# A change to a kernel

A Trainium2 kernel in raw Bass. Each change is traced through the code before it is run; then its result is given, and at the end why.

## The inputs

From the reference program:

~~~python
D_MODEL = 1024
BATCH = 1
SEQ = 256
DEPTH = 1
DEC_BATCH = 8
DEC_SEQ = 4
PAST_LEN = 2048
PAGE_SIZE = 128
MIX_DIM = D_MODEL
RWKV_DIM = MIX_DIM // 2
HEAD_DIM = 64
RWKV_HEADS = RWKV_DIM // HEAD_DIM
CONV_DIM = MIX_DIM - RWKV_DIM
CONV_WIDTH = 31
DECAY_LORA = 64
AAA_LORA = 64
GATE_LORA = 128
VRES_LORA = 32
SHIFT_DIM = 3 * RWKV_DIM + DECAY_LORA + AAA_LORA + GATE_LORA
PROJ_DIM = SHIFT_DIM + 2 * CONV_DIM
N_EXPERTS = 32
TOP_K = 4
D_FF = D_MODEL
SWIGLU_LIMIT = 7.0
SWIGLU_ALPHA = 1.702
EXPERT_BLOCK = 128
LN_EPS = 1e-5
GN_EPS = 64e-5
DEEPNORM_ALPHA = (2 * DEPTH) ** 0.25
DEEPNORM_BETA = (8 * DEPTH) ** -0.25
kernel_name = "rwkv7_conformer_conv_moe_deepnorm_adaln_step"
~~~

The reference program's inputs, by name, type and shape:

~~~text
x_prompt: float32 [1, 256, 1024]
x_sample: float32 [8, 4, 1024]
state_wkv: float32 [1, 8, 8, 64, 64]
state_shift: float32 [1, 8, 1792]
state_conv: float32 [1, 8, 30, 512]
c_prompt: float32 [1, 1024]
c_sample: float32 [8, 1024]
w_in: float32 [1, 1024, 2816]
tm_mu: float32 [1, 1792]
w0: float32 [1, 512]
w2: float32 [1, 64, 512]
a0: float32 [1, 512]
a2: float32 [1, 64, 512]
g2: float32 [1, 128, 512]
v0: float32 [0, 512]
v1: float32 [0, 512, 32]
v2: float32 [0, 32, 512]
k_k: float32 [1, 512]
k_a: float32 [1, 512]
r_k: float32 [1, 8, 64]
lnx_g: float32 [1, 512]
lnx_b: float32 [1, 512]
conv_w: float32 [1, 31, 512]
conv_b: float32 [1, 512]
conv_ln_g: float32 [1, 512]
conv_ln_b: float32 [1, 512]
w_out: float32 [1, 1024, 1024]
ada_w: float32 [1, 1024, 6144]
ada_b: float32 [1, 6144]
ln1_g: float32 [1, 1024]
ln1_b: float32 [1, 1024]
ln2_g: float32 [1, 1024]
ln2_b: float32 [1, 1024]
router_w: float32 [1, 1024, 32]
router_b: float32 [1, 32]
w_gu: float32 [1, 32, 1024, 2048]
b_gu: float32 [1, 32, 2048]
w_dn: float32 [1, 32, 1024, 1024]
b_dn: float32 [1, 32, 1024]
~~~

## The kernel

This version passes the check below. Parts that the changes do not touch are left out, as marked.

~~~python
from contextlib import ExitStack
import concourse.bass as bass
from concourse import mybir
F32 = mybir.dt.float32
I32 = mybir.dt.int32
U32 = mybir.dt.uint32
ALU = mybir.AluOpType
ACT = mybir.ActivationFunctionType
AX = mybir.AxisListType.X
P = 128
D = 1024
KD = D // P
NPR = 256
NB, NT = 8, 4
NS = NB * NT
N = NPR + NS
TILES = [(0, P), (P, P), (NPR, NS)]
H, HD = 8, 64
CH = 4
SH = 14
ZB = 22
EXT = 1 + NPR + NB * (1 + NT)
TAPS = 31
PC = TAPS - 1 + NPR
SC = TAPS - 1 + NT
UW = PC + NB * SC
L = 32
E = 32
FF = D
C = 64
MAXIT = E + (N * 4) // (C + 1)
END_BANKS = [0, 3, 4, 5, 6, 7]
VECTOR_SUM = (0, 1)
ALPHA = 2.0 ** 0.25
C0 = 0.6065306597126334
SHIFT_ORDER = [4, 5, 6, 7, 12, 13, 0, 1, 2, 3, 8, 9, 10, 11]
Z_K, Z_LORA, Z_R = CH, CH + 2, 2 * CH + 2
POOL_CH = 2
WB = 6
NORM_STEPS = [("stats", 0), ("stats", 1), ("factors", 0), ("stats", 2), ("factors", 1), ("out", 0), ("factors", 2),
              ("out", 1), ("out", 2)]
LN_EPS, GN_EPS = 1e-5, 64e-5
LIMIT, SWI = 7.0, 1.702
def columns(*widths):
    at, table = 0, {}
    for name, width in widths:
        table[name] = at
        at += width
    return table, at
PAR, NPAR = columns(("mu", SH), ("w0", CH), ("a0", CH), ("kk", CH), ("ka", CH), ("rk", CH), ("lg", CH), ("lb", CH),
                    ("cw", CH * TAPS), ("cb", CH), ("cg", CH), ("cbt", CH), ("adab", 2 * KD))
CST, NCST = columns(("ident", P), ("tri", 2 * P), ("low", P), ("tri_s", 2 * NS), ("low_s", NS), ("scan", N),
                    ("head", P), ("c512", P), ("sel", P + NS), ("before", P), ("ones", P),
                    ("slot", C), ("bmask", NB), ("item", MAXIT + 1))
def rounds(t):
    return 4 if t < 2 else 1
SLOTS = 10
FIRST = 4
PER_LOOP = 5
PEELED = E % PER_LOOP
FILLS = 6 * PER_LOOP // SLOTS
def place(j, c):
    p = FIRST + 6 * j + c
    return p % SLOTS, p // SLOTS + (p % SLOTS >= FIRST)
def psum_units():
# ... lines 66 to 75 left out
            if m < rounds(t):
                names += [f"NT{t}_{m}_{g}" for g in range(2)]
            names += [f"TT{t}_{m}_{g}" for g in range(2)]
        names += [f"W{t}", f"ZA{t}", f"ZV{t}"]
        if t < 2:
            for q in range(4):
                names += [f"U{t}_{q}_0", f"U{t}_{q}_1", f"Y{t}_{q}_0", f"Y{t}_{q}_1", f"S{t}_{q}"]
        else:
            names += ["cv", "UY0", "UY1", "Us"] + [f"Ss{b}" for b in range(CH)]
        names += [f"Y{t}"]
    names += [f"gm{b}" for b in range(CH)] + [f"gv{b}" for b in range(CH)]
    names += [f"{x}_{t}_{j}" for x in ("g1", "mix") for t in range(3) for j in range(2) if (x, t) != ("g1", 1)]
    for t in range(3):
        names += [f"{x}_{t}_{j}" for x in ("sc2", "sh2") for j in range(2)] if t != 1 else []
        names += [f"hT{t}_{j}" for j in range(2)] + [f"lg{t}"]
    names += ["rank0", "rank1", "rank2", "count", "gt0", "gt1", "gt2"]
    table = {n: (i % 7, i // 7) for i, n in enumerate(names)}
    table.update(row0=(7, 0), row1=(7, 1))
    return table
class Counted:
    def __init__(self, eng, step):
        self.eng, self.step, self.n = eng, step, {}
    def __call__(self, ins, sem=None, wait=True):
        sem = self.step if sem is None else sem
        self.n[sem.name] = self.n.get(sem.name, 0) + 1
        ins.then_inc(sem, 1)
        if wait:
            self.eng.wait_ge(sem, self.n[sem.name])
def build(nc, io):
    unit = psum_units()
    with ExitStack() as ctx:
        def sem(name):
            return ctx.enter_context(nc.semaphore(name))
        arena = ctx.enter_context(nc.sbuf_tensor("arena", [P, 53000], F32))
        cumi = ctx.enter_context(nc.sbuf_tensor("cumi", [P, E + 1], I32))
        item_i = ctx.enter_context(nc.sbuf_tensor("item_i", [P, MAXIT + 1], I32))
        top_i = ctx.enter_context(nc.sbuf_tensor("top_i", [P, 3, 8], U32))
        slot_i = ctx.enter_context(nc.sbuf_tensor("slot_i", [P, 12], U32))
        ps = ctx.enter_context(nc.psum_tensor("ps", [P, 8, 512], F32))
        y_dram = nc.dram_tensor("y_slots", (MAXIT * C, D), F32, kind="Internal").ap()
        res_dram = nc.dram_tensor("residual", (3, P, D), F32, kind="Internal").ap()
        gate2_dram = nc.dram_tensor("gate2_rows", (9, 2, 512), F32, kind="Internal").ap()
        def at(off, *shape):
            n = 1
            for s in shape:
                n *= s
            a = arena[:, off:off + n]
            if len(shape) == 2:
                a = a.rearrange("p (a b) -> p a b", a=shape[0])
            if len(shape) == 3:
                a = a.rearrange("p (a b c) -> p a b c", a=shape[0], b=shape[1])
            return a
        W = CH * N
# ... lines 129 to 132 left out
        o += NPAR
        cst = at(o, NCST)
        o += NCST
        h2 = at(o, 3, D)
        o += 3 * D
        gslot = at(o, 3, E)
        o += 3 * E
        gates = at(o, 3, 4)
        o += 12
        gT = at(o, N)
        o += N
        small = at(o, 400)
        o += 400
        moe0 = o
# ... lines 147 to 149 left out
        o += 4 * P
        pick = at(o, 3, C)
        o += 3 * C
        sel_e = at(o, C)
        o += C
        gateS, sigS, linS, actS, yS = [at(o + 512 * i, 512) for i in range(5)]
        actT = at(o + 2560, 4, P)
        gS = at(40960 + NPAR + CST["tri"], 512)
        item_m, item_f = at(o, MAXIT + 1, E), at(o + 2048, MAXIT + 1)
        assert o + 3072 <= 53000
# ... lines 160 to 168 left out
        AR = at(25216, CH, 2, N)
# ... lines 170 to 186 left out
        ada_buf = [at(32768 + i * 4096, KD, 512) for i in range(2)]
        ada_first = ada_buf + [at(16640 + i * 4096, KD, 512) for i in range(2)]
        win_buf = [at(25216 + i * 1024, KD, P) for i in range(WB)]
        w_out = at(32768, KD, D)
        lora = at(moe0 + 512, 2, 512)
        shift_in = at(moe0, SH, NB)
        shift_out = at(moe0 + 6144, SH, 9)
        cvr = at(MK0 + 3072, N)
        omk = small[:, 0:CH]
        xin, lnp, xa, tA = at(0, 3, D), at(3072, 2, D), at(5120, 3, D), at(moe0 + 2304, 2, D)
        oh, mk, lgt, Gd, ohs = at(11264, 12, E), at(11648, 3, E), at(11744, 3, E), at(11840, 3, E), at(moe0 + 2 * FF, 12, E)
        rw, rb, h2T = at(12288, KD, E), at(12544, E), at(moe0, KD, N)
        stats = small[:, 320:356].rearrange("p (t a b) -> p t a b", t=3, a=2)
        mv, rstd, nmr = small[:, 356:362].rearrange("p (t a) -> p t a", t=3), small[:, 362:365], small[:, 365:368]
        top_v, idxf, esum = small[:, 20:28], small[:, 28:36], small[:, 40:41]
        e4 = small[:, 236:248].rearrange("p (t k) -> p t k", t=3)
        cnt, npf, npt, cumf = small[:, 48:80], small[:, 80:112], small[:, 112:144], small[:, 144:177]
        sidx, slotv = small[:, 180:192], small[:, 192:288]
        yg, fr = at(0, 12, D), at(36352, 3, D)
        fx, fg, fln, bdn = at(24576, 3, D), at(27648, 2, D), at(30720, 2, D), at(32768, D)
        dgate = at(34816, 12, P)
        def c_(name, w, n=P, p0=0):
            return cst[p0:p0 + n, CST[name]:CST[name] + w]
        def p_(name, i):
            return par[:, PAR[name] + i:PAR[name] + i + 1]
        ident = c_("ident", P)
        def smp(a):
            return a.rearrange("p (b t) -> p b t", b=NB)
        filled = [sem(f"bank{b}_filled") for b in range(8)]
        emptied = [sem(f"bank{b}_emptied") for b in range(8)]
        (conv_rest_done, cond_in, sum_ready, norm_ready, normed, dgate_ready, prod_done, router_in, zero_ready, ring_free, var_ready, root_ready, params_in, x_in, rows_in, ada_used, states_in, lora_in, wkv_in, wout_in, tail_in, moe_in, csig_ready, cs_ready,
         h_ready, zm_ready, tanh_ready, gsig_ready, u_ready, sq_ready, rk_ready, cum_ready, exp_ready, tilde_ready,
         st_ready, tt0_ready, zr_ready, um_ready, conv_done, ysq_ready, yc_ready, cvc_ready, cvsq_ready, cvn_ready,
         cvsg_ready, cat_ready, x1_ready, h2_ready, delta_ready, e4_ready, mask_ready, gd_ready, shift_ready,
         table_ready, stored, spilled, vstep, astep) = [sem(n) for n in (
             "conv_rest_done cond_in sum_ready norm_ready normed dgate_ready conv_products router_in zero_ready ring_free var_ready root_ready params_in x_in rows_in ada_used states_in lora_in wkv_in wout_in tail_in moe_in csig_ready cs_ready "
             "h_ready zm_ready tanh_ready gsig_ready u_ready sq_ready rk_ready cum_ready exp_ready tilde_ready "
             "st_ready tt0_ready zr_ready um_ready conv_done ysq_ready yc_ready cvc_ready cvsq_ready cvn_ready "
             "cvsg_ready cat_ready x1_ready h2_ready delta_ready e4_ready mask_ready gd_ready shift_ready "
             "table_ready stored spilled vector_step scalar_step").split()]
        first_in = [sem(f"ada_first_in{i}") for i in range(4)]
        ada_in = [sem(f"ada_in{i}") for i in range(2)]
        win_in = [sem(f"win_in{i}") for i in range(WB)]
        chunk_in = [sem(f"place{i}_in") for i in range(SLOTS)]
        (slot_ready, pick_ready, sel_ready, gathered, rows_read, tokens_turned, hTe_ready, gu_done, gate_ready, lin_ready, sig_ready, prod_ready, act_ready,
         act_turned, actT_ready, dn_done, y_out, y_stored, final_in, bias_ready, out_ready, fstep) = [
             sem(n) for n in ("slot_ready pick_ready sel_ready gathered rows_read tokens_turned hTe_ready gu_done gate_ready lin_ready sig_ready "
                              "prod_ready act_ready act_turned actT_ready dn_done y_out y_stored final_in bias_ready "
                              "out_ready final_step").split()]
        rowsg_in = [sem(f"rows_gathered{t}") for t in range(3)]
        def evicted(eng, name):
            b, i = unit[name]
            eng.wait_ge(emptied[b], i + 1)
        def arrived(eng, name):
            b, i = unit[name]
            eng.wait_ge(filled[b], i + 1)
            return ps[:, b, :]
        def read(ins, name):
            ins.then_inc(emptied[unit[name][0]], 1)
            return name
        block = ctx.enter_context(nc.Block())
        @block.sync
        def _(sp):
            sp.dma_start(cT, io["cT"]).then_inc(cond_in, 16)
            def load_ada(n):
                if n < 6:
                    arrived(sp, "first")
                elif n == 9:
                    arrived(sp, "row0")
                else:
                    sp.wait_ge(ada_used, n - 5 - (n > 9))
                sp.dma_start(ada_buf[n % 2], io["ada"][n]).then_inc(ada_in[n % 2], 16)
            for n in range(4):
                sp.dma_start(ada_first[n], io["ada"][n]).then_inc(first_in[n], 16)
                if n == 1:
                    sp.dma_start(cst, io["cst"]).then_inc(params_in, 16)
                    sp.dma_start(par, io["par"]).then_inc(params_in, 16)
            sp.dma_start(hT, io["xT"]).then_inc(x_in, 16)
# ... lines 265 to 282 left out
            for j in range(2):
                sp.dma_start(y_dram[E * C:MAXIT * C, 512 * j:512 * j + 512].rearrange("(p a) n -> p a n", p=64),
                             zero[0:64, :].unsqueeze(1).to_broadcast([64, MAXIT - E, 512])).then_inc(y_stored, 16)
            sp.wait_ge(shift_ready, 2)
            sp.dma_start(io["shift_out"], shift_out).then_inc(stored, 16)
# ... lines 288 to 311 left out
            for i in range(2):
                sp.dma_start(lnp[:, i, :], io["ln"][i:i + 1, :].to_broadcast([P, D])).then_inc(tail_in, 16)
            sp.dma_start(rw, io["rw"]).then_inc(tail_in, 16)
            sp.dma_start(rb[0:1, :], io["rb"]).then_inc(tail_in, 16)
            wg, wd = io["w_gu"], io["w_dn"]
            def load(j, chunks, i=0):
                for c in chunks:
                    s = place(j, c)[0]
                    if c < 4:
                        to, w, n = gu_at[s], wg, 256
                    else:
                        to, w, n = dn_at[s], wd, 512
                    r0 = n * (c % 4)
                    sp.dma_start(to, w[bass.ds(i * PER_LOOP + j, 1), r0:r0 + n, :].rearrange("e (k p) n -> p (e k) n", p=P)
                                 ).then_inc(chunk_in[s], 16)
            def items_through(e):
                return sp.value_load(cumi[0:1, bass.ds(e, 1)], min_val=1, max_val=MAXIT)
# ... lines 329 to 338 left out
            load(1, (0, 1, 3))
            sp.wait_ge(table_ready, 5)
            for n in ("gt0", "gt1", "gt2"):
                arrived(sp, n)
# ... lines 343 to 358 left out
            g2 = gate2_dram.rearrange("c j n -> c (j n)")
            sp.dma_start(fg[:, 0, :], g2[0:1, :].to_broadcast([P, D])).then_inc(final_in, 16)
            for b in range(NB):
                sp.dma_start(fg[NT * b:NT * b + NT, 1, :], g2[1 + b:2 + b, :].to_broadcast([NT, D])).then_inc(final_in, 16)
            for i in range(2):
                sp.dma_start(fln[:, i, :], io["ln"][2 + i:3 + i, :].to_broadcast([P, D])).then_inc(final_in, 16)
            for t, (a, n) in enumerate(TILES):
                sp.wait_ge(out_ready, t + 1)
# ... lines 367 to 369 left out
        def _(pool):
# ... lines 371 to 374 left out
            def windows(k):
                yield (products[:, :, 0:NPR], ue[:, 0:POOL_CH, bass.ds(k, NPR)],
                       taps[:, 0:POOL_CH, bass.ds(k, 1)].to_broadcast([P, POOL_CH, NPR]))
                for c in range(POOL_CH):
                    us = ue[:, c, PC:UW].rearrange("p (b s) -> p b s", b=NB)
                    yield (smp(products[:, c, NPR:N]), us[:, :, bass.ds(k, NT)],
                           taps[:, c, bass.ds(k, 1)].unsqueeze(2).to_broadcast([P, NB, NT]))
# ... lines 382 to 386 left out
            with pool.Fori(0, TAPS) as k:
# ... lines 388 to 392 left out
                pool.wait_ge(conv_done, k + 2)
            pool.wait_ge(table_ready, 5)
            total = pool.value_load(cumi[0:1, E:E + 1], min_val=0, max_val=MAXIT)
            mark = small[:, 314:315]
# ... lines 397 to 411 left out
        def _(pe):
            def open_(name):
                b, i = unit[name]
                if i:
                    pe.wait_ge(emptied[b], i)
                return ps[:, b, :]
            def close(ins, name):
                ins.then_inc(filled[unit[name][0]], 1)
            def mm(out, lhsT, rhs, first=True, last=True):
                return nc.tensor.matmul(out, lhsT, rhs, start=first, stop=last)
            def turn(out, src, n=P):
                return nc.tensor.transpose(out, src, ident[0:n, 0:n])
            pe.wait_ge(cs_ready, 1)
# ... lines 425 to 455 left out
            def project(b):
                q = open_(f"z{b}")
                pe.wait_ge(win_in[b % WB], 16 * (b // WB + 1))
                for k in range(KD):
                    last = mm(q[:, 0:N], win_buf[b % WB][:, k, :], hT[:, k, :], k == 0, k == KD - 1)
                close(last, f"z{b}")
# ... lines 462 to 651 left out
            def picks(p0, t):
                c0, n = (0, P) if t < 2 else (P, NS)
                return c_("sel", P + NS, 9, p0)[:, c0:c0 + n]
            def spread(name, r, j, t):
                close(mm(open_(name)[0:TILES[t][1], :], picks(32 * j, t), rows[32 * j:32 * j + 9, r, :]), name)
# ... lines 657 to 662 left out
            for part, k0 in enumerate((CH, 0)):
                pe.wait_ge(cat_ready, CH * (part + 1))
                for t, (a, n) in enumerate(TILES):
                    for j in range(2):
                        name = f"mix_{t}_{j}"
                        q = ps[:, unit[name][0], :] if part else open_(name)
                        for k in range(k0, k0 + CH):
                            last = mm(q[0:n, :], cat[:, k, a:a + n], w_out[:, k, 512 * j:512 * j + 512],
# ... lines 671 to 674 left out
            for t, (a, n) in enumerate(TILES):
# ... lines 676 to 680 left out
                for j in range(2):
                    pe.wait_ge(h2_ready, 2 * t + j + 1)
                    q = open_(f"hT{t}_{j}")
                    for b in range(4):
                        last = turn(q[:, n * b:n * b + n], h2[0:n, t, 512 * j + P * b:512 * j + P * b + P], n)
                    close(last, f"hT{t}_{j}")
                for j in range(2):
                    evicted(pe, f"hT{t}_{j}")
                q = open_(f"lg{t}")
                for k in range(KD):
                    mm(q[0:n, 0:E], h2T[:, k, a:a + n], rw[:, k, :], k == 0, False)
                close(mm(q[0:n, 0:E], c_("ones", n, 1), rb[0:1, :], False, True), f"lg{t}")
            pe.wait_ge(mask_ready, 3)
            for t, (a, n) in enumerate(TILES):
                q = open_(f"rank{t}")
                for s in range(t):
                    mm(q[0:n, 0:E], c_("ones", n), mk[:, s, :], s == 0, False)
                close(mm(q[0:n, 0:E], c_("before", n, n), mk[0:n, t, :], t == 0, True), f"rank{t}")
            q = open_("count")
            for t, (a, n) in enumerate(TILES):
                last = mm(q[:, 0:E], c_("ones", P, n), mk[0:n, t, :], t == 0, t == 2)
            close(last, "count")
            pe.wait_ge(gd_ready, 3)
            for t, (a, n) in enumerate(TILES):
                close(turn(open_(f"gt{t}")[0:E, 0:n], Gd[0:n, t, :], n), f"gt{t}")
            for name in ("rank0", "rank1", "rank2", "count", "gt0", "gt1", "gt2"):
                evicted(pe, name)
            pe.wait_ge(table_ready, 5)
            pe.wait_ge(moe_in, 16)
            qG, qT, qY, qH = ps[:, 0, :], ps[:, 3, :], ps[:, 4, :], ps[:, 5, :]
            def gather(it):
                pe.wait_ge(pick_ready, it + 1)
                for t, (a, n) in enumerate(TILES):
                    for j in range(2):
                        last = mm(qG[64 * j:64 * j + 64, :], pick[0:n, t, :], h2[0:n, t, 512 * j:512 * j + 512],
                                  t == 0, t == 2)
                last.then_inc(gathered, 1)
            def bias(it):
                pe.wait_ge(gate_ready, it + 1)
                pe.wait_ge(lin_ready, it + 1)
                pe.wait_ge(sel_ready, it + 1)
                for x in range(2):
                    for j in range(2):
                        mm(ps[64 * j:64 * j + 64, 1 + x, :], sel_e[0:E, :],
                           b_gu[0:E, FF * x + 512 * j:FF * x + 512 * j + 512], True, False)
            def turn_tokens(it):
                pe.wait_ge(rows_read, it + 1)
                for b in range(4):
                    last = turn(qH[:, P * b:P * b + P], gS[:, P * b:P * b + P])
                last.then_inc(tokens_turned, 1)
            gather(0)
            bias(0)
            turn_tokens(0)
            def expert(j, i=0):
                e = i * PER_LOOP + j
                first = pe.value_load(cumi[0:1, bass.ds(e, 1)], min_val=0, max_val=MAXIT)
                end = pe.value_load(cumi[0:1, bass.ds(e + 1, 1)], min_val=0, max_val=MAXIT)
                with pe.Fori(first, end) as it:
                    pe.wait_ge(hTe_ready, it + 1)
                    for k in range(KD):
                        s, fills = place(j, k // 2)
                        if k % 2 == 0:
                            pe.wait_ge(chunk_in[s], i * (16 * FILLS) + 16 * fills)
                        for x in range(2):
                            for h in range(2):
                                last = mm(ps[64 * h:64 * h + 64, 1 + x, :], hTe[:, k % 4, C * (k // 4):C * (k // 4) + C],
                                          gu_at[s][:, k % 2, FF * x + 512 * h:FF * x + 512 * h + 512], False, k == KD - 1)
                    last.then_inc(gu_done, 1)
                    gather(it + 1)
                    pe.wait_ge(act_ready, it + 1)
                    for b in range(4):
                        last = turn(qT[:, P * b:P * b + P], actS[:, P * b:P * b + P])
                    last.then_inc(act_turned, 1)
                    bias(it + 1)
                    turn_tokens(it + 1)
                    pe.wait_ge(actT_ready, it + 1)
                    pe.wait_ge(y_out, it + 1)
                    for k in range(KD):
                        s, fills = place(j, 4 + k // 4)
                        if k % 4 == 0:
                            pe.wait_ge(chunk_in[s], i * (16 * FILLS) + 16 * fills)
                        for h in range(2):
                            last = mm(qY[64 * h:64 * h + 64, :], actT[:, k % 4, C * (k // 4):C * (k // 4) + C],
                                      dn_at[s][:, k % 4, 512 * h:512 * h + 512], k == 0, k == KD - 1)
                    last.then_inc(dn_done, 1)
            for j in range(PEELED):
                expert(j)
            with pe.Fori(0, E // PER_LOOP) as i:
                for j in range(PEELED, PEELED + PER_LOOP):
                    expert(j, i)
            total = pe.value_load(cumi[0:1, E:E + 1], min_val=1, max_val=MAXIT)
            pe.wait_ge(y_out, total + 1)
            pe.wait_ge(moe_in, 32)
            for t, (a, n) in enumerate(TILES):
                for j in range(2):
                    last = mm(ps[0:n, END_BANKS[2 * t + j], :], gT[0:E, a:a + n], bdn[0:E, 512 * j:512 * j + 512],
                              True, (t, j) == VECTOR_SUM)
                    if (t, j) == VECTOR_SUM:
                        last.then_inc(bias_ready, 1)
            pe.wait_ge(dgate_ready, 12)
            for t, (a, n) in enumerate(TILES):
                pe.wait_ge(rowsg_in[t], 64)
                for j in range(2):
                    if (t, j) == VECTOR_SUM:
                        continue
                    for k in range(4):
                        last = mm(ps[0:n, END_BANKS[2 * t + j], :], dgate[0:n, 4 * t + k, 0:n],
                                  yg[0:n, 4 * t + k, 512 * j:512 * j + 512], False, k == 3)
                    last.then_inc(sum_ready, 1)
        @block.scalar
        def _(act):
# ... lines 792 to 794 left out
            def root(x):
                roots.append(0)
                act.wait_ge(var_ready, len(roots))
                run(f(x, x, ACT.Sqrt), root_ready, wait=False)
# ... lines 799 to 801 left out
            def keep(p):
                b = SHIFT_ORDER[p]
                q = arrived(act, f"z{p}")
                run(nc.scalar.copy(zs[:, b, 1:1 + NPR], q[:, 0:NPR]), wait=False)
                read(nc.scalar.copy(smp_ext(zs[:, b, 1 + NPR:EXT])[:, :, 1:1 + NT], smp(q[:, NPR:N])), f"z{p}")
            def glu_gate(c):
                u = f"z{SH + 2 * c}"
                read(f(usg[:, c, :], arrived(act, u)[:, 0:N], ACT.Sigmoid), u)
# ... lines 810 to 835 left out
            for t, (a, n) in enumerate(TILES):
# ... lines 837 to 840 left out
                for m in range(1, rounds(t) + 1):
# ... lines 842 to 844 left out
                    for g in range(2):
                        if m < rounds(t):
                            u = f"NT{t}_{m}_{g}"
                            read(nc.scalar.copy(NTb[m % 2][0:n, g, :], arrived(act, u)[0:n, 0:CH * n]), u)
                read(nc.scalar.copy(W1[0:n, :], arrived(act, f"W{t}")[0:n, :]), f"W{t}")
                q = arrived(act, f"ZA{t}")
                if t < 2:
                    read(nc.scalar.copy(ZAT, q), f"ZA{t}")
                    for c in range(4):
                        for g in range(2):
                            pr = slice(64 * g, 64 * g + 64)
                            u = f"Y{t}_{c}_{g}"
                            read(nc.scalar.copy(YT[pr, :, a + L * c:a + L * c + L],
                                                arrived(act, u)[pr, 0:CH * L].rearrange("p (b n) -> p b n", b=CH)), u)
                else:
                    read(nc.scalar.copy(ZR[:, :, 0, :], q[:, 0:CH * n].rearrange("p (b n) -> p b n", b=CH)), f"ZA{t}")
                    root(cvr)
                    for g in range(2):
                        pr = slice(64 * g, 64 * g + 64)
                        qv = arrived(act, f"UY{g}")[:, 0:2 * CH * NS].rearrange("p (b a n) -> p b a n", b=CH, a=2)
                        run(nc.scalar.copy(Utr[pr, :, :], qv[pr, :, 0, :]), wait=False)
                        read(nc.scalar.copy(YT[pr, :, NPR:N], qv[pr, :, 1, :]), f"UY{g}")
                    for b in range(CH):
                        act.wait_ge(cvn_ready, b + 1)
# ... lines 869 to 874 left out
            def normalise(x, t, n):
                normed_n.append(0)
                act.wait_ge(norm_ready, len(normed_n))
                run(f(x, x, ACT.Identity, scale=rstd[0:n, t:t + 1], bias=nmr[0:n, t:t + 1]), normed, wait=False)
            for i, t in enumerate((0, 2)):
                n = TILES[t][1]
                for j in range(2):
                    u = f"g1_{t}_{j}"
                    read(nc.scalar.copy(tA[0:n, i, 512 * j:512 * j + 512], arrived(act, u)[0:n, :]), u)
            for kind, t in NORM_STEPS:
                a, n = TILES[t]
                if kind == "stats":
                    root(rstd[0:n, t:t + 1])
                elif kind == "factors":
                    normalise(xa[0:n, t, :], t, n)
            for t, (a, n) in enumerate(TILES):
                for j in range(2):
                    u = f"hT{t}_{j}"
                    read(nc.scalar.copy(h2T[:, 4 * j:4 * j + 4, a:a + n],
                                        arrived(act, u)[:, 0:4 * n].rearrange("p (b n) -> p b n", b=4)), u)
                u = f"lg{t}"
                read(nc.scalar.copy(lgt[0:n, t, :], arrived(act, u)[0:n, 0:E]), u)
                for i in ((), (0,), (1, 2))[t]:
                    act.wait_ge(delta_ready, i + 1)
                    m = TILES[i][1]
                    run(f(e4[0:m, i, :], e4[0:m, i, :], ACT.Exp), e4_ready, wait=False)
            for t, (a, n) in enumerate(TILES):
                read(nc.scalar.copy(gT[0:E, a:a + n], arrived(act, f"gt{t}")[0:E, 0:n]), f"gt{t}")
            nc.scalar.copy(small[:, 315:316], small[:, 313:314]).then_inc(y_out, 1)
            act.wait_ge(table_ready, 5)
            total = act.value_load(cumi[0:1, E:E + 1], min_val=1, max_val=MAXIT)
            act.wait_ge(gathered, 1)
            nc.scalar.copy(gS, ps[:, 0, :]).then_inc(rows_read, 1)
            with act.Fori(0, total) as it:
                act.wait_ge(gate_ready, it + 2)
                f(sigS, gateS, ACT.Sigmoid, scale=SWI).then_inc(sig_ready, 1)
                act.wait_ge(gathered, it + 2)
                nc.scalar.copy(gS, ps[:, 0, :]).then_inc(rows_read, 1)
                act.wait_ge(dn_done, it + 1)
                act.wait_ge(y_stored, it * 32 + 32)
                nc.scalar.copy(yS, ps[:, 4, :]).then_inc(y_out, 1)
                act.wait_ge(y_out, it + 2)
                for j in range(2):
                    act.dma_start(y_dram[bass.ds(it * C, C), 512 * j:512 * j + 512],
                                  yS[64 * j:64 * j + 64, :]).then_inc(y_stored, 16)
            for kind, t in NORM_STEPS:
                a, n = TILES[t]
                if kind == "stats":
# ... lines 923 to 926 left out
        def _(dve):
            run = Counted(dve, vstep)
            V = nc.vector
            tt, ts, stt = V.tensor_tensor, V.tensor_scalar, V.scalar_tensor_tensor
            def free(ins, name):
                read(ins, name)
                evicted(dve, name)
            def ask_root(count):
                count(V.memset(small[:, 313:314], 0.0), var_ready, wait=False)
                roots.append(0)
                return len(roots)
            def invert_root(x, count=run):
                n = ask_root(count)
                dve.wait_ge(root_ready, n)
                count(V.reciprocal(x, x))
            roots = []
            run(V.memset(zs[:, :, 0:1], 0.0))
            run(V.memset(gslot, -1.0))
            dve.wait_ge(cond_in, 16)
            dve.wait_ge(csig_ready, 1)
            run(tt(cs, cs, cT, ALU.mult), cs_ready)
            dve.wait_ge(params_in, 32)
            run(ts(omk, par[:, PAR["ka"]:PAR["ka"] + CH], -1.0, 1.0, ALU.mult, ALU.add))
            q = arrived(dve, "first")
            for j in range(4):
# ... lines 952 to 954 left out
                else:
                    run(ins, wait=False)
            ab = par[:, PAR["adab"]:PAR["adab"] + 16].unsqueeze(2).to_broadcast([P, 16, 9])
            for j in range(4):
                u = f"modT{j}"
# ... lines 960 to 970 left out
            def condition_rows(r):
                if r == 0:
                    dve.wait_ge(rows_in, 64)
                q = arrived(dve, f"row{r}")
                for j in range(4):
                    s = slice(32 * j, 32 * j + 9)
                    ins = tt(rows[s, r, :], q[s, :], adab[s, r, :], ALU.add)
                    if j == 3:
                        free(ins, f"row{r}")
                    else:
                        run(ins, wait=False)
# ... lines 982 to 985 left out
            def shift(p):
                b = SHIFT_ORDER[p]
                evicted(dve, f"z{p}")
                run(tt(dprev[:, 0:NPR], zs[:, b, 0:NPR], zs[:, b, 1:1 + NPR], ALU.subtract), wait=False)
                run(tt(smp(dprev[:, NPR:N]), zse[b][:, :, 0:NT], zse[b][:, :, 1:1 + NT], ALU.subtract))
                run(stt(zm[:, b, 0:NPR], dprev[:, 0:NPR], p_("mu", b), zs[:, b, 1:1 + NPR], ALU.mult, ALU.add), wait=False)
                run(stt(smp(zm[:, b, NPR:N]), smp(dprev[:, NPR:N]), p_("mu", b), zse[b][:, :, 1:1 + NT], ALU.mult,
                        ALU.add), zm_ready)
            def glu(c):
                evicted(dve, f"z{SH + 2 * c}")
                u = f"z{SH + 2 * c + 1}"
                q = arrived(dve, u)
                run(tt(ue[:, c, TAPS - 1:PC], q[:, 0:NPR], usg[:, c, 0:NPR], ALU.mult), u_ready)
                us = ue[:, c, PC:UW].rearrange("p (b s) -> p b s", b=NB)
                run(tt(us[:, :, TAPS - 1:SC], smp(q[:, NPR:N]), smp(usg[:, c, NPR:N]), ALU.mult), u_ready)
                read(V.memset(small[:, 310:311], 0.0), u)
# ... lines 1002 to 1074 left out
            for t, (a, n) in enumerate(TILES):
# ... lines 1076 to 1079 left out
                if t == 2:
# ... lines 1081 to 1083 left out
                    free(tt(cv, cv, arrived(dve, "cm")[:, 0:N].unsqueeze(1).to_broadcast([P, CH, N]), ALU.subtract), "cm")
                    run(V.memset(small[:, 312:313], 0.0), cvc_ready, wait=False)
                TTb = [at(nbuf[4 + y], 2, CH, n) for y in range(2)]
                for h in range(H):
# ... lines 1088 to 1128 left out
                    def spread_samples(b, i, x):
                        for g in range(2):
                            hs = slice(HD * (2 * b + g), HD * (2 * b + g) + HD)
                            run(tt(masked[b % 2][0:NS, i, g, :].rearrange("p (s v) -> p s v", s=NB),
                                   x[:, hs].unsqueeze(1).to_broadcast([NS, NB, HD]), bm, ALU.mult), um_ready)
# ... lines 1134 to 1164 left out
            for b in range(CH):
                free(tt(YT[:, b, :], YT[:, b, :], arrived(dve, f"gm{b}")[:, 0:N], ALU.subtract), f"gm{b}")
                run(V.memset(small[:, 311:312], 0.0), yc_ready, wait=False)
            for b in range(CH):
                free(ts(yrs[:, b, :], arrived(dve, f"gv{b}")[:, 0:N], GN_EPS, None, ALU.add), f"gv{b}")
            y_root = ask_root(run)
            dve.wait_ge(root_ready, y_root)
# ... lines 1172 to 1177 left out
            def norm_step(kind, t, x, g, b, step, ready):
                n = TILES[t][1]
                r1, m1 = rstd[0:n, t:t + 1], nmr[0:n, t:t + 1]
                if kind == "stats":
                    for j in range(2):
                        step(V.bn_stats(stats[0:n, t, j, :], x[:, 512 * j:512 * j + 512]), wait=(j == 1))
                    step(V.bn_aggr(mv[0:n, t, :], stats[0:n, t, :, :]))
                    step(ts(r1, mv[0:n, t, 1:2], LN_EPS, None, ALU.add))
                    asked[t] = ask_root(step)
                elif kind == "factors":
# ... lines 1188 to 1195 left out
            def mixed(t):
                n = TILES[t][1]
                for j in range(2):
                    js = slice(512 * j, 512 * j + 512)
                    evicted(dve, f"g1_{2 * (t // 2)}_{j}")
                    u = f"mix_{t}_{j}"
                    free(tt(xa[0:n, t, js], tA[0:n, t // 2, js], arrived(dve, u)[0:n, :], ALU.mult), u)
                run(stt(xa[0:n, t, :], xin[0:n, t, :], ALPHA, xa[0:n, t, :], ALU.mult, ALU.add))
            def modulated(t):
                n = TILES[t][1]
                for j in range(2):
                    js = slice(512 * j, 512 * j + 512)
                    u = f"sc2_{2 * (t // 2)}_{j}"
                    run(stt(h2[0:n, t, js], arrived(dve, u)[0:n, :], 1.0, xa[0:n, t, js], ALU.add, ALU.mult))
                for j in range(2):
                    js = slice(512 * j, 512 * j + 512)
                    u = f"sh2_{2 * (t // 2)}_{j}"
                    run(tt(h2[0:n, t, js], h2[0:n, t, js], arrived(dve, u)[0:n, :], ALU.add), h2_ready)
                if t > 0:
                    for i, x in enumerate(("sc2", "sh2")):
                        for j in range(2):
                            c0 = 224 + 4 * t + 2 * i + j
                            read(V.memset(small[:, c0:c0 + 1], 0.0), f"{x}_{2 * (t // 2)}_{j}")
            def choose_experts(t):
                n = TILES[t][1]
                u = f"lg{t}"
                evicted(dve, u)
                run(V.max(top_v[0:n, :], lgt[0:n, t, :]))
                run(V.max_index(top_i[0:n, t, :], top_v[0:n, :], lgt[0:n, t, :]))
                run(V.tensor_copy(idxf[0:n, :], top_i[0:n, t, :]))
                run(ts(e4[0:n, t, :], top_v[0:n, 0:4], top_v[0:n, 0:1], None, ALU.subtract), delta_ready)
                o4 = oh[0:n, 4 * t:4 * t + 4, :]
                run(tt(o4, c_("item", E, n).unsqueeze(1).to_broadcast([n, 4, E]),
                       idxf[0:n, 0:4].unsqueeze(2).to_broadcast([n, 4, E]), ALU.is_equal))
                run(tt(mk[0:n, t, :], o4[:, 0, :], o4[:, 1, :], ALU.add))
                run(tt(mk[0:n, t, :], mk[0:n, t, :], o4[:, 2, :], ALU.add))
                run(tt(mk[0:n, t, :], mk[0:n, t, :], o4[:, 3, :], ALU.add), mask_ready)
            def weigh_experts(t):
                n = TILES[t][1]
                o4 = oh[0:n, 4 * t:4 * t + 4, :]
                dve.wait_ge(e4_ready, t + 1)
                run(V.tensor_reduce(esum[0:n, :], e4[0:n, t, :], AX, ALU.add))
                run(V.reciprocal(esum[0:n, :], esum[0:n, :]))
                run(ts(gates[0:n, t, :], e4[0:n, t, :], esum[0:n, :], None, ALU.mult))
                run(ts(Gd[0:n, t, :], o4[:, 0, :], gates[0:n, t, 0:1], None, ALU.mult))
                for k in range(1, 4):
                    run(stt(Gd[0:n, t, :], o4[:, k, :], gates[0:n, t, k:k + 1], Gd[0:n, t, :], ALU.mult, ALU.add),
                        gd_ready if k == 3 else None)
            dve.wait_ge(tail_in, 16 * 7)
            for kind, t in NORM_STEPS:
                if kind == "stats":
                    mixed(t)
                norm_step(kind, t, xa[0:TILES[t][1], t, :], lnp[:, 0, :], lnp[:, 1, :], run, x1_ready)
                if kind == "out":
                    modulated(t)
                    if t:
                        choose_experts(t - 1)
            weigh_experts(0)
            choose_experts(2)
            weigh_experts(1)
            weigh_experts(2)
            free(V.tensor_copy(cnt, arrived(dve, "count")[:, 0:E]), "count")
            run(ts(npf, cnt, float(C), 1.0, ALU.is_gt, ALU.add))
            for i in range(2, (N - 1) // C + 1):
                run(ts(npt, cnt, float(C * i), None, ALU.is_gt))
                run(tt(npf, npf, npt, ALU.add))
            run(V.memset(cumf[:, 0:1], 0.0))
            run(V.tensor_tensor_scan(cumf[:, 1:E + 1], c_("ones", E), npf, 0.0, ALU.mult, ALU.add))
            for t, (a, n) in enumerate(TILES):
                s = slotv[0:n, 0:E]
                u = f"rank{t}"
                free(stt(s, cumf[0:n, 0:E], float(C), arrived(dve, u)[0:n, 0:E], ALU.mult, ALU.add), u)
                run(stt(gslot[0:n, t, :], s, 1.0, mk[0:n, t, :], ALU.add, ALU.mult))
                run(ts(gslot[0:n, t, :], gslot[0:n, t, :], -1.0, None, ALU.add))
                o4 = ohs[0:n, 4 * t:4 * t + 4, :]
                run(tt(o4, oh[0:n, 4 * t:4 * t + 4, :], s.unsqueeze(1).to_broadcast([n, 4, E]), ALU.mult))
                run(V.tensor_reduce(sidx[0:n, 4 * t:4 * t + 4], o4, AX, ALU.add))
                run(V.tensor_copy(slot_i[0:n, 4 * t:4 * t + 4], sidx[0:n, 4 * t:4 * t + 4]), table_ready)
            run(V.tensor_copy(cumi[:, :], cumf), table_ready)
            run(tt(item_m, c_("item", MAXIT + 1).unsqueeze(2).to_broadcast([P, MAXIT + 1, E]),
                   cumf[:, 1:E + 1].unsqueeze(1).to_broadcast([P, MAXIT + 1, E]), ALU.is_ge))
            run(V.tensor_reduce(item_f, item_m, AX, ALU.add))
            run(ts(item_i[:, :], item_f, float(E - 1), None, ALU.min), table_ready)
            slot = c_("slot", C)
            for i, m in enumerate((gate_ready, lin_ready)):
                V.memset(small[:, 316 + i:317 + i], 0.0).then_inc(m, 1)
            def choose(it):
                e = dve.value_load(item_i[0:1, bass.ds(it, 1)], min_val=0, max_val=E - 1)
                ts(slot, slot, float(C), None, ALU.add).then_inc(slot_ready, 1)
                dve.wait_ge(slot_ready, it + 1)
                tt(pick, gslot[:, :, bass.ds(e, 1)].to_broadcast([P, 3, C]),
                   slot.unsqueeze(1).to_broadcast([P, 3, C]), ALU.is_equal).then_inc(pick_ready, 1)
                V.tensor_copy(sel_e[0:E, :], cst[0:E, bass.ds(e + CST["ident"], 1)].to_broadcast([E, C])
                              ).then_inc(sel_ready, 1)
            choose(0)
            total = dve.value_load(cumi[0:1, E:E + 1], min_val=1, max_val=MAXIT)
            with dve.Fori(0, total) as it:
                dve.wait_ge(tokens_turned, it + 1)
                V.tensor_copy(hTe, ps[:, 5, :].rearrange("p (b c) -> p b c", b=4)).then_inc(hTe_ready, 1)
                choose(it + 1)
                dve.wait_ge(gu_done, it + 1)
                ts(gateS, ps[:, 1, :], LIMIT, None, ALU.min).then_inc(gate_ready, 1)
                ts(linS, ps[:, 2, :], LIMIT, -LIMIT, ALU.min, ALU.max).then_inc(lin_ready, 1)
                dve.wait_ge(sig_ready, it + 1)
                tt(gateS, gateS, sigS, ALU.mult).then_inc(prod_ready, 1)
                dve.wait_ge(prod_ready, it + 1)
                stt(actS, linS, 1.0, gateS, ALU.add, ALU.mult).then_inc(act_ready, 1)
                dve.wait_ge(act_turned, it + 1)
                V.tensor_copy(actT, ps[:, 3, :].rearrange("p (b c) -> p b c", b=4)).then_inc(actT_ready, 1)
            fin = Counted(dve, fstep)
            dve.wait_ge(gu_done, total)
            for t, (a, n) in enumerate(TILES):
                for k in range(4):
                    ts(dgate[0:n, 4 * t + k, 0:n], ident[0:n, 0:n], gates[0:n, t, k:k + 1], None, ALU.mult
                       ).then_inc(dgate_ready, 1)
            dve.wait_ge(final_in, 16 * 14)
            for kind, t in NORM_STEPS:
                n = TILES[t][1]
                if kind == "stats":
                    for j in (1, 0):
                        js = slice(512 * j, 512 * j + 512)
                        x, q = fr[0:n, t, js], ps[0:n, END_BANKS[2 * t + j], :]
                        if (t, j) == VECTOR_SUM:
                            dve.wait_ge(bias_ready, 1)
# ... lines 1320 to 1329 left out
def smp_ext(a):
    return a.rearrange("p (b t) -> p b t", b=NB)
def kernel(**inputs):
# ... lines 1333 to 1337 left out
    def blocks(v):
        v = v.reshape(v.shape[:-1] + (-1, P))
        return np.moveaxis(v, (-1, -2), (0, 1))
    cst = np.zeros((P, NCST), f)
    def put(name, a):
        cst[0:a.shape[0], CST[name]:CST[name] + a.shape[1]] = a
    i = np.arange(P)
    same = (i[:, None] // L) == (i[None, :] // L)
    put("ident", np.eye(P, dtype=f))
    put("tri", np.concatenate([same & (i[:, None] < i[None, :]), same & (i[:, None] <= i[None, :])], 1).astype(f))
    put("low", (same & (i[:, None] > i[None, :])).astype(f))
# ... lines 1349 to 1355 left out
    put("scan", np.tile(reset, (P, 1)))
# ... lines 1357 to 1366 left out
    put("slot", np.tile(np.arange(C, dtype=f) - C, (P, 1)))
    put("item", np.tile(np.arange(MAXIT + 1, dtype=f), (P, 1)))
# ... lines 1369 to 1375 left out
    def cols(w, width):
        return w.reshape(KD, P, -1, width).transpose(2, 1, 0, 3)
# ... lines 1378 to 1380 left out
    arrays = {
        "cst": cst, "par": par, "cT": blocks(cond), "xT": blocks(tokens), "x": tokens,
        "adab_rows": np.stack([np.tile(ada_b[[4 + g, 8 + g]][None], (9, 1, 1)) for g in range(4)]),
# ... lines 1384 to 1398 left out
    io = {k[3:]: nc.dram_tensor(k, v.shape, mybir.dt.from_np(v.dtype), kind="ExternalInput").ap()
          for k, v in arrays.items()}
    for k, shape in outs.items():
        io[k] = nc.dram_tensor(f"out_{k}", shape, F32, kind="ExternalOutput").ap()
# ... lines 1403 to 1415 left out
~~~

## The check

Each version is built for the chip and then run in the instruction-level simulator with its race detector on. The run must end, and the outputs must be finite and agree with the reference within bounds. A version can fail by a data race, a semaphore race, a deadlock, NaN or inf, wrong values, a read of memory that it has not written, or a refusal by the build. The simulator fills memory that was never written with NaN and refuses most reads of bytes that still belong to an earlier tile. The race detector takes semaphore waits and drains, with what follows from them, as order. Queue order serves between TensorE's matmuls and transposes, except in the row-tile case below; on another engine it does not order a compute instruction's write after an earlier compute instruction's read, whatever the distance. It also counts as data races, when nothing orders them, two engines on one PSUM bank and 32-partition quadrant, reads included; two matmuls from different row tiles of one tiling mode into one bank and quadrant; and two Pool instructions in which different Q7 cores both read or both write the same 16 partitions, the cores being counted from each operand's start partition. A wait on an engine's compute instruction covers its earlier compute instructions. Most reads of SBUF or PSUM bytes last written under another tensor's name are refused, padding included.

## Change 1, to the kernel above

~~~diff
--- before.py
+++ after.py
@@ -88,9 +88,9 @@
     for t in range(3):
         names += [f"{x}_{t}_{j}" for x in ("sc2", "sh2") for j in range(2)] if t != 1 else []
         names += [f"hT{t}_{j}" for j in range(2)] + [f"lg{t}"]
-    names += ["rank0", "rank1", "rank2", "count", "gt0", "gt1", "gt2"]
+    names += ["rank0", "rank1", "rank2", "count"]
     table = {n: (i % 7, i // 7) for i, n in enumerate(names)}
-    table.update(row0=(7, 0), row1=(7, 1))
+    table.update(row0=(7, 0), row1=(7, 1), gt0=(7, 2), gt1=(7, 3), gt2=(7, 4))
     return table
 class Counted:
     def __init__(self, eng, step):
@@ -700,12 +700,8 @@
             for t, (a, n) in enumerate(TILES):
                 last = mm(q[:, 0:E], c_("ones", P, n), mk[0:n, t, :], t == 0, t == 2)
             close(last, "count")
-            pe.wait_ge(gd_ready, 3)
-            for t, (a, n) in enumerate(TILES):
-                close(turn(open_(f"gt{t}")[0:E, 0:n], Gd[0:n, t, :], n), f"gt{t}")
-            for name in ("rank0", "rank1", "rank2", "count", "gt0", "gt1", "gt2"):
+            for name in ("rank0", "rank1", "rank2", "count"):
                 evicted(pe, name)
-            pe.wait_ge(table_ready, 5)
             pe.wait_ge(moe_in, 16)
             qG, qT, qY, qH = ps[:, 0, :], ps[:, 3, :], ps[:, 4, :], ps[:, 5, :]
             def gather(it):
@@ -731,6 +727,10 @@
             gather(0)
             bias(0)
             turn_tokens(0)
+            pe.wait_ge(gd_ready, 3)
+            for t, (a, n) in enumerate(TILES):
+                close(turn(open_(f"gt{t}")[0:E, 0:n], Gd[0:n, t, :], n), f"gt{t}")
+            pe.wait_ge(table_ready, 5)
             def expert(j, i=0):
                 e = i * PER_LOOP + j
                 first = pe.value_load(cumi[0:1, bass.ds(e, 1)], min_val=0, max_val=MAXIT)
@@ -898,13 +898,13 @@
                     act.wait_ge(delta_ready, i + 1)
                     m = TILES[i][1]
                     run(f(e4[0:m, i, :], e4[0:m, i, :], ACT.Exp), e4_ready, wait=False)
+            nc.scalar.copy(small[:, 315:316], small[:, 313:314]).then_inc(y_out, 1)
+            act.wait_ge(gathered, 1)
+            nc.scalar.copy(gS, ps[:, 0, :]).then_inc(rows_read, 1)
             for t, (a, n) in enumerate(TILES):
                 read(nc.scalar.copy(gT[0:E, a:a + n], arrived(act, f"gt{t}")[0:E, 0:n]), f"gt{t}")
-            nc.scalar.copy(small[:, 315:316], small[:, 313:314]).then_inc(y_out, 1)
             act.wait_ge(table_ready, 5)
             total = act.value_load(cumi[0:1, E:E + 1], min_val=1, max_val=MAXIT)
-            act.wait_ge(gathered, 1)
-            nc.scalar.copy(gS, ps[:, 0, :]).then_inc(rows_read, 1)
             with act.Fori(0, total) as it:
                 act.wait_ge(gate_ready, it + 2)
                 f(sigS, gateS, ACT.Sigmoid, scale=SWI).then_inc(sig_ready, 1)
@@ -1253,7 +1253,6 @@
             weigh_experts(0)
             choose_experts(2)
             weigh_experts(1)
-            weigh_experts(2)
             free(V.tensor_copy(cnt, arrived(dve, "count")[:, 0:E]), "count")
             run(ts(npf, cnt, float(C), 1.0, ALU.is_gt, ALU.add))
             for i in range(2, (N - 1) // C + 1):
@@ -1262,11 +1261,25 @@
             run(V.memset(cumf[:, 0:1], 0.0))
             run(V.tensor_tensor_scan(cumf[:, 1:E + 1], c_("ones", E), npf, 0.0, ALU.mult, ALU.add))
             for t, (a, n) in enumerate(TILES):
-                s = slotv[0:n, 0:E]
+                s = slotv[0:n, E * t:E * t + E]
                 u = f"rank{t}"
                 free(stt(s, cumf[0:n, 0:E], float(C), arrived(dve, u)[0:n, 0:E], ALU.mult, ALU.add), u)
                 run(stt(gslot[0:n, t, :], s, 1.0, mk[0:n, t, :], ALU.add, ALU.mult))
                 run(ts(gslot[0:n, t, :], gslot[0:n, t, :], -1.0, None, ALU.add))
+            slot = c_("slot", C)
+            for i, m in enumerate((gate_ready, lin_ready)):
+                V.memset(small[:, 316 + i:317 + i], 0.0).then_inc(m, 1)
+            def choose(it, e):
+                ts(slot, slot, float(C), None, ALU.add).then_inc(slot_ready, 1)
+                dve.wait_ge(slot_ready, it + 1)
+                tt(pick, gslot[:, :, bass.ds(e, 1)].to_broadcast([P, 3, C]),
+                   slot.unsqueeze(1).to_broadcast([P, 3, C]), ALU.is_equal).then_inc(pick_ready, 1)
+                V.tensor_copy(sel_e[0:E, :], cst[0:E, bass.ds(e + CST["ident"], 1)].to_broadcast([E, C])
+                              ).then_inc(sel_ready, 1)
+            choose(0, 0)
+            weigh_experts(2)
+            for t, (a, n) in enumerate(TILES):
+                s = slotv[0:n, E * t:E * t + E]
                 o4 = ohs[0:n, 4 * t:4 * t + 4, :]
                 run(tt(o4, oh[0:n, 4 * t:4 * t + 4, :], s.unsqueeze(1).to_broadcast([n, 4, E]), ALU.mult))
                 run(V.tensor_reduce(sidx[0:n, 4 * t:4 * t + 4], o4, AX, ALU.add))
@@ -1276,23 +1289,11 @@
                    cumf[:, 1:E + 1].unsqueeze(1).to_broadcast([P, MAXIT + 1, E]), ALU.is_ge))
             run(V.tensor_reduce(item_f, item_m, AX, ALU.add))
             run(ts(item_i[:, :], item_f, float(E - 1), None, ALU.min), table_ready)
-            slot = c_("slot", C)
-            for i, m in enumerate((gate_ready, lin_ready)):
-                V.memset(small[:, 316 + i:317 + i], 0.0).then_inc(m, 1)
-            def choose(it):
-                e = dve.value_load(item_i[0:1, bass.ds(it, 1)], min_val=0, max_val=E - 1)
-                ts(slot, slot, float(C), None, ALU.add).then_inc(slot_ready, 1)
-                dve.wait_ge(slot_ready, it + 1)
-                tt(pick, gslot[:, :, bass.ds(e, 1)].to_broadcast([P, 3, C]),
-                   slot.unsqueeze(1).to_broadcast([P, 3, C]), ALU.is_equal).then_inc(pick_ready, 1)
-                V.tensor_copy(sel_e[0:E, :], cst[0:E, bass.ds(e + CST["ident"], 1)].to_broadcast([E, C])
-                              ).then_inc(sel_ready, 1)
-            choose(0)
             total = dve.value_load(cumi[0:1, E:E + 1], min_val=1, max_val=MAXIT)
             with dve.Fori(0, total) as it:
                 dve.wait_ge(tokens_turned, it + 1)
                 V.tensor_copy(hTe, ps[:, 5, :].rearrange("p (b c) -> p b c", b=4)).then_inc(hTe_ready, 1)
-                choose(it + 1)
+                choose(it + 1, dve.value_load(item_i[0:1, bass.ds(it + 1, 1)], min_val=0, max_val=E - 1))
                 dve.wait_ge(gu_done, it + 1)
                 ts(gateS, ps[:, 1, :], LIMIT, None, ALU.min).then_inc(gate_ready, 1)
                 ts(linS, ps[:, 2, :], LIMIT, -LIMIT, ALU.min, ALU.max).then_inc(lin_ready, 1)
~~~

### Trace

**Step 1. The diff in order.**
- `psum_units`: `gt0..gt2` leave the seven-bank rotation and become bank 7, uses 2, 3, 4.
- Tensor, first hunk: the three `Gd` transposes, the waits `gd_ready` 3 and `table_ready` 5, and the evictions of `gt*` go away before the first gather.
- Tensor, second hunk: the transposes and both waits come back after `turn_tokens(0)`.
- Scalar: the `y_out` seed and first `gS` copy move ahead of the `gT` copies and of `table_ready` 5.
- Vector: `weigh_experts(2)` moves below the `gslot` loop and `choose(0, 0)`. The slices `s` of `slotv` become `[E*t, E*t+E)`. The table loop is split in two.
- Vector: `slot`, the two seeding memsets and `choose` move up. `choose` takes `e`, which is constant 0 first and later a loaded value at `it + 1`.

**Step 2. Bank 7 uses.** Is the count consistent? `row0` and `row1` are uses 0 and 1, and `free(ins, f"row{r}")` empties each, so `emptied[7]` is 2. `gt0` opens at 2 and closes `filled[7]` to 3. Scalar's copy makes `emptied[7]` 3, which opens `gt1`. `gt2` opens at 4 and fills to 5. Sync's `arrived(sp, n)` waits for 3, 4, 5. The counts agree. The middle lines of `psum_units` are left out, but the old update shows only the rows explicitly in bank 7.

**Step 3. Banks free for the first gather.** Only `rank0..2` and `count` are evicted now, which is four consecutive banks of seven. The other three were last used by `hT2_0`, `hT2_1` and `lg2`, since the names before `rank0` end with those. `evicted(pe, f"hT{t}_{j}")` covers the first two. For `lg2`, `choose_experts(2)` runs `evicted(dve, u)` before `mask_ready` reaches 3, and tensor runs `pe.wait_ge(mask_ready, 3)`. All seven are covered.

**Step 4. A wait cycle?** Vector reaches `choose(0, 0)`, giving `pick_ready` 1 and `sel_ready` 1, with `gate_ready` and `lin_ready` seeded to 1. Tensor gathers and makes `gathered` 1. Scalar copies `gS` and makes `rows_read` 1. Tensor turns, then waits for `gd_ready` 3, which `weigh_experts(2)` supplies without needing tensor. The `gt` units then alternate with scalar. `table_ready` is 3 + 1 + 1 = 5. One dependency stays open: `pe.wait_ge(moe_in, 16)` precedes the `gt` closes for which sync waits. The issue point of that load is left out. `ohs` at `moe0 + 2 * FF` beginning just past 2048 columns suggests an early load at `moe0`, but this is not shown.

**Step 5. First item's expert.** `npf` is `is_gt(64) + 1`, at least 1, so `cumf[:, 1]` is at least 1 and item 0 compares `0 >= cumf` false for every expert. Its table value is 0, equal to the constant. The last trip, `it = total - 1`, reads `item_i` at `total`, at most 49, inside 50 columns, as the old `choose(it + 1)` did.

**Step 6. `gS`, `pick`, `sel_e` written earlier.** `gS` covers constant columns 128 to 640: `tri`, `low`, `tri_s`, `low_s` and the first 32 columns of `scan`. Remaining vector work reads `ones` and `item`, which lie beyond `head` at 896. With o after `hTe` at moe0 + 2560 (taking the hidden lines as `b_gu` then `hTe`), `pick` and `sel_e` fill up to moe0 + 2816. `item_m` starts there, and `ohs` ends at moe0 + 2432. No overlap of `pick` and `sel_e` with `item_m` or `ohs` follows from the printed layout.

**Step 7. `slotv` widened.** It is `small[:, 192:288]`. Before, every trip used 192 to 224. Now:
- t = 0 writes 192 to 224, on 128 partitions.
- t = 1 writes 224 to 256, on 128 partitions.
- t = 2 writes 256 to 288, on 32 partitions.

What else lives there? `e4 = small[:, 236:248].rearrange("p (t k) -> p t k", t=3)`. So `e4[:, 2, :]` is columns 244 to 248, inside the t = 1 slice. The old `weigh_experts(2)` read it before the loop, and the loop then touched only columns below 224. The new one reads it after the loop.

**Step 8. Who accesses columns 244 to 248, and in what order.** Vector writes the deltas in `choose_experts(2)`, making `delta_ready` 3. Scalar then runs `f(e4[0:m, i, :], e4[0:m, i, :], ACT.Exp)` for i = 2, reading and writing partitions 0 to 31, and increments `e4_ready` to 3. Vector's `free(stt(s, cumf[0:n, 0:E], ...), u)` at t = 1 writes the same columns on partitions 0 to 127.

Does anything order scalar's third Exp before this write? `dve.wait_ge(e4_ready, t + 1)` inside `weigh_experts(1)` waits only for 2. The wait for 3 is in `weigh_experts(2)`, now later. `arrived(dve, "count")` and `arrived(dve, "rank1")` lead to tensor instructions, whose last scalar dependencies are the evictions of `hT2` and `lg2`. Scalar issues `lg2`'s copy before the Exp loop, so that eviction does not cover the Exp. `mask_ready` 3 comes from vector itself. The intervening `run` waits are vector's own steps. The old wait for `e4_ready` 3 ahead of the loop was the only edge, and it is gone. The overview page of the Trainium skill says engines have independent streams and synchronize only through semaphores, so elapsed time provides no order.

**Step 9. What follows in values.** If the Exp lands first, the t = 1 slots of experts 20 to 23 replace its results. `weigh_experts(2)` then reduces `cumf*64 + rank` numbers, giving finite but wrong gates for the sample tokens. `gates` feeds both `Gd` and `dgate`, so the outputs for those tokens are wrong. If the Exp lands last, it works on slot numbers, which can overflow. The `e4` rows for t = 0 and 1 were already consumed by their `weigh_experts` calls, and the t = 1 slot values at 244 to 248 feed the later `o4` product as well.

**Step 10. Remaining places.** `gT` is read at the end after `y_out` reaches `total + 1`, whose scalar instruction follows the `gT` copies. That wait also covers bank 7's last `gt2` reader before the final sum uses bank 7. Sync's reuse of the table region waits for `table_ready` 5 and all three `gt` arrivals, which cover vector's `oh` reads and tensor's `Gd` reads.

**Step 11. Weighing.** The overlap of `slotv` for t = 1 with `e4[:, 2, :]` gives an unordered scalar read and write against a vector write, independent of how the times fall. The wrong gates come from the same overlap but would appear only at the comparison. The unseen `moe_in` load is a lesser doubt. The forecast is a data race on `small` columns 244 to 248.

Verdict before the run: it fails with a data race (chance of passing: 3 in 100).

### Result

The version failed with a data race.

~~~text
RaceCondition: Single-core race (core 0)
WRITE(arena) without proper synchronization with prior op WRITE(arena) which is Activation instruction #146, but this WRITE is only synchronized with Activation instructions through #145.
Prior Instruction I-3590 : ACT Activation wait:S[delta_ready]>=3 out=[dt.float32@arena_set+46556:[[53000, 32], [1, 4]]] in=[dt.float32@arena_set+46556:[[53000, 32], [1, 4]], 0, 1, 0] func=ActivationFunctionType.Exp  update:S[e4_ready]++1
Current Instruction I-4815 : DVE TensorScalarPtr wait:S[bank3_filled]>=34 out=[dt.float32@arena_set+46536:[[53000, 128], [1, 32]]] in=[dt.float32@arena_set+46456:[[53000, 128], [1, 32]], 64, dt.float32@ps_set+1536:[[4096, 128], [1, 32]]] op0=AluOpType.mult reverse0=False op1=AluOpType.add reverse1=False apply_transpose=False is_tensor_scalar_addr=False is_scalar_tensor_tensor=True is_tensor_tensor_scan=False negate_second_output=False  update:S[bank3_emptied]++1
~~~

## Trying a fix

Steps 7 and 8 found this fault. The prior write, offset 46556, is the third Exp on `e4[:, 2, :]`; the current one, 46536 with width 32, is the t = 1 `s`, 20 columns lower. A wait would still leave the deltas overwritten, so `slotv` needs columns apart from `e4`.

~~~diff
--- before.py
+++ after.py
@@ -202,5 +202,5 @@
         e4 = small[:, 236:248].rearrange("p (t k) -> p t k", t=3)
         cnt, npf, npt, cumf = small[:, 48:80], small[:, 80:112], small[:, 112:144], small[:, 144:177]
-        sidx, slotv = small[:, 180:192], small[:, 192:288]
+        sidx, slotv = small[:, 180:192], small[:, 48:144]
         yg, fr = at(0, 12, D), at(36352, 3, D)
         fx, fg, fln, bdn = at(24576, 3, D), at(27648, 2, D), at(30720, 2, D), at(32768, D)
~~~

The three slices become columns 48 to 144, those of `cnt`, `npf` and `npt`, whose last reads end with the waited scan. `cumf` starts at 144 and `e4` at 236, so both stay whole until the last use. No count or space total changes. The remaining risk is a fault hidden behind the first: the unprinted issue point of the `moe_in` load, a left-out user of these columns, or the earlier `gS` copy. Chance of passing: 84 in 100.

The patched version passed the check.

The patched version passed, so within the check the three slices clear `e4`, and neither `moe_in`, a left-out user of columns 48 to 144 nor the earlier `gS` copy does harm; it was not run on a chip. The patch cures the fault, adds no wait and gives up no part of the change. "A wait would still leave the deltas overwritten" is inexact: after a wait for `e4_ready` 3 those columns hold the Exp's results, and it is these that the t = 1 slots would still overwrite before `weigh_experts(2)` reads them.

## Why change 1 failed

The deciding rule, applied by the message and stated by the overview page of the Trainium skill, is that engines are ordered only through semaphores. In the first kernel `weigh_experts(2)` waited for `e4_ready` 3 before the rank loop, and the loop's `s` stayed in columns 192 to 224.

A chip would be harmed too, by the code. Even when the Exp lands first, slot numbers replace its results on partitions 0 to 31, and `weigh_experts(2)` then makes gates from them (not run).

The trace in hindsight. The forecast was right, and steps 7 and 8 decided it. The pass of the patched version settles the doubt of step 4 over `moe_in` within the check, since that order is unchanged there. Steps 4 and 6 rested partly on left-out lines: the issue point of the load, and the layout of `b_gu` and `hTe`. The list of constants in step 6 is incomplete: `choose` also reads `ident` and `slot`, and the `dgate` products read `ident`; both constants lie outside the columns 128 to 640 that `gS` covers, so the conclusion of the step stands. The wrong gates of step 9 come from the same overlap, which the patched version does not have; that outcome was not run.

To carry over. When a change widens or moves a scratch slice, or moves a block holding a cross-engine wait below writes to the scratch, work out the new columns against every other view of the same scratch, and list which semaphore value still precedes each write.
